# A change to a kernel

A Trainium2 kernel in raw Bass. Each change is traced through the code before it is run; then its result is given, and at the end why.

## The inputs

From the reference program:

~~~python
D_MODEL = 1024
BATCH = 1
SEQ = 256
DEPTH = 1
DEC_BATCH = 8
DEC_SEQ = 8
PAST_LEN = 2048
PAGE_SIZE = 128
MIX_WIDTH = D_MODEL
ATTN_WIDTH = MIX_WIDTH // 2
CONV_CH = MIX_WIDTH - ATTN_WIDTH
N_HEADS = 8
HEAD_DIM = ATTN_WIDTH // N_HEADS
MOBA_BLOCK = 256
MOBA_TOPK = 3
Q_CHUNK = 32
CONV_K = 31
GN_GROUPS = 8
D_FF = ((8 * D_MODEL // 3 + 255) // 256) * 256
DEEPNORM_ALPHA = (2.0 * DEPTH) ** 0.25
DEEPNORM_BETA = (8.0 * DEPTH) ** -0.25
LN_EPS = 1e-5
NEG_INF = -1e30
kernel_name = 'hymba_moba_conformer_macaron_decoder_step'
_drawn_inputs = setup_inputs
def setup_inputs(seed: int = 0) -> dict:
    key = jax.random.key(seed)
    ks = jax.random.split(key, 32)
    n_pages = PAST_LEN // PAGE_SIZE
    n_pool = (DEC_BATCH * n_pages * 5) // 4
    f32 = jnp.float32
    def nrm(k, shape, s):
        return jax.random.normal(k, shape, f32) * s
    w_in = nrm(ks[8], (DEPTH, D_MODEL, 3 * ATTN_WIDTH + 2 * CONV_CH), D_MODEL ** -0.5)
    w_in = w_in.at[:, :, 2 * ATTN_WIDTH:3 * ATTN_WIDTH].multiply(DEEPNORM_BETA)
    page_table = jax.random.permutation(ks[5], n_pool)[:DEC_BATCH * n_pages].reshape(DEC_BATCH, n_pages).astype(jnp.int32)
    return {
        'x_prompt': nrm(ks[0], (BATCH, SEQ, D_MODEL), 1.0),
        'x_sample': nrm(ks[1], (DEC_BATCH, DEC_SEQ, D_MODEL), 1.0),
        'cache_k': nrm(ks[2], (DEPTH, n_pool, N_HEADS, PAGE_SIZE, HEAD_DIM), 1.0),
        'cache_v': nrm(ks[3], (DEPTH, n_pool, N_HEADS, PAGE_SIZE, HEAD_DIM), 1.0),
        'state_conv': nrm(ks[4], (DEPTH, DEC_BATCH, CONV_K - 1, CONV_CH), 1.0),
        'page_table': page_table,
        'c_prompt': nrm(ks[6], (BATCH, D_MODEL), 1.0),
        'c_sample': nrm(ks[7], (DEC_BATCH, D_MODEL), 1.0),
        'w_ada': nrm(ks[9], (DEPTH, D_MODEL, 9 * D_MODEL), D_MODEL ** -0.5),
        'b_ada': nrm(ks[10], (DEPTH, 9 * D_MODEL), 0.02),
        'ffn1_wg': nrm(ks[11], (DEPTH, D_MODEL, D_FF), D_MODEL ** -0.5),
        'ffn1_wu': nrm(ks[12], (DEPTH, D_MODEL, D_FF), D_MODEL ** -0.5),
        'ffn1_wd': nrm(ks[13], (DEPTH, D_FF, D_MODEL), D_FF ** -0.5 * DEEPNORM_BETA),
        'w_in': w_in,
        'w_dw': nrm(ks[14], (DEPTH, CONV_K, CONV_CH), CONV_K ** -0.5),
        'b_dw': nrm(ks[15], (DEPTH, CONV_CH), 0.02),
        'gn_g': 1.0 + nrm(ks[16], (DEPTH, CONV_CH), 0.05),
        'gn_b': nrm(ks[17], (DEPTH, CONV_CH), 0.02),
        'beta_attn': 1.0 + nrm(ks[18], (DEPTH, ATTN_WIDTH), 0.05),
        'beta_conv': 1.0 + nrm(ks[19], (DEPTH, CONV_CH), 0.05),
        'w_out': nrm(ks[20], (DEPTH, MIX_WIDTH, D_MODEL), MIX_WIDTH ** -0.5 * DEEPNORM_BETA),
        'ffn2_wg': nrm(ks[21], (DEPTH, D_MODEL, D_FF), D_MODEL ** -0.5),
        'ffn2_wu': nrm(ks[22], (DEPTH, D_MODEL, D_FF), D_MODEL ** -0.5),
        'ffn2_wd': nrm(ks[23], (DEPTH, D_FF, D_MODEL), D_FF ** -0.5 * DEEPNORM_BETA),
        'ln_g': 1.0 + nrm(ks[24], (DEPTH, 3, D_MODEL), 0.05),
        'ln_b': nrm(ks[25], (DEPTH, 3, D_MODEL), 0.02),
    }
def setup_inputs(seed=0):
    import zlib
    import numpy as np
    out = dict(_drawn_inputs(seed))
    spreads = {}
    factors = {'b_dw': 8.0, 'gn_g': 7.606, 'gn_b': 22.089, 'beta_attn': 64.0, 'beta_conv': 8.0}
    for name, (base, spread) in spreads.items():
        noise = np.random.default_rng([zlib.crc32(name.encode()), seed]).standard_normal(out[name].shape)
        drawn = base * np.exp(spread * noise) if base else spread * noise
        out[name] = __import__('jax').numpy.asarray(drawn.astype(out[name].dtype))
    for name, factor in factors.items():
        out[name] = (out[name] * factor).astype(out[name].dtype)
    return out
~~~

## The kernel

This version passes the check below. Parts that the changes do not touch are left out, as marked.

~~~python
from contextlib import ExitStack
import numpy as np
import concourse.bass as bass
from concourse import mybir
F32 = mybir.dt.float32
F32R = mybir.dt.float32r
I32 = mybir.dt.int32
U32 = mybir.dt.uint32
ALU = mybir.AluOpType
ACT = mybir.ActivationFunctionType
AX = mybir.AxisListType.X
AXY = mybir.AxisListType.XY
P = 128
D = 1024
NCH = D // P
SEQ = 256
DB, DT = 8, 8
NS = DB * DT
T = SEQ + NS
NH, HD = 8, 64
AW = NH * HD
NHP = AW // P
CC = 512
NCC = CC // P
# ... lines 25 to 35 left out
UC = 256
RING = 4
UMAX = NCH * UC
CB = ST + SEQ + DB * (ST + DT)
SB = ST + DT
QG = 32
C_ID, C_SEL, C_LN, C_GN, C_REL = 0, P, P + 16, 2 * P + 16, 3 * P + 16
C_POS = C_REL + 3 * P
C_OWN = C_POS + 4 * P
C_IOTA = C_OWN + 120
C_RC = C_IOTA + 8
C_M = C_RC + 8
C_EPS = C_M + 1
# ... lines 49 to 55 stand in the diff
    c[:, C_ID:C_ID + P] = np.eye(P)
    c[:, C_LN:C_LN + P] = 1.0 / D
    c[:, C_GN:C_GN + P] = (p[:, None] // 64 == p[None, :] // 64) / 64.0
    for at, q0, keys in ((0, 0, P), (P, P, 2 * P)):
        rel = np.arange(keys)[None, :] - (q0 + p[:, None])
        c[:, C_REL + at:C_REL + at + keys] = np.where(rel <= 0, rel, -3e34)
    for r in range(9):
        c[r::QG, C_SEL + r] = 1.0
    col = np.arange(P)
    wide = np.arange(4 * P)
# ... lines 66 to 68 left out
    key = np.arange(120) - 56
    ok = (key[None, :] >= 0) & (key[None, :] <= t[:, None]) & (r[:, None] == h[:, None] % 2)
    c[:, C_OWN:C_OWN + 120] = np.where(ok, m[:, None] * (key[None, :] - t[:, None]), NEG)
    c[:, C_IOTA:C_IOTA + 8] = np.arange(8)[None, :]
    c[:, C_RC:C_RC + 8] = m[:, None] * (BLK * np.arange(8)[None, :] - PAST + (r - t)[:, None])
    c[:, C_M] = m
    c[:, C_EPS] = EPS
    c[:, C_SUM:C_SUM + P] = (h[:, None] == h[None, :]) & (t[:, None] == t[None, :])
    c[:, C_SWAP:C_SWAP + P] = (h[:, None] == h[None, :]) & (t[:, None] == t[None, :]) & (r[:, None] != r[None, :])
    for e in range(2):
# ... lines 79 to 84 stand in the diff
KVN, KV_RING = 64, 8
ADAN = 9 * D // UC
ADA_DN = ADAN - 6
FOLD = 32
ADA_ORDER = [0, 4, 1, 5, 2, 6, 3, 7]
# ... lines 90 to 94 left out
def down_size(u):
    return DN_CHUNKS[u % 3] * UC
# ... lines 97 to 106 left out
def head_turned(slot):
    return head_scored(slot - 2)
def head_done(slot):
    return head_scored(slot - 3)
MIX_ORDER = [4, 5, 6, 7, 0, 1, 2, 3]
# ... lines 112 to 118 stand in the diff
    return max((n for n in range(kvi) if kv_slot(n) == kv_slot(kvi)), default=None)
def keys_at(j, k):
    return (0, 8, 24, 40)[j] + k
def values_at(j, k):
    return (16, 32, 48, 56)[j] + k
def kv_chunk(kvi):
    for j in range(4):
        if 0 <= kvi - keys_at(j, 0) < 8:
            return "k", j, kvi - keys_at(j, 0)
        if 0 <= kvi - values_at(j, 0) < 8:
            return "v", j, kvi - values_at(j, 0)
SLOTS = 2
def slot_w(phase, u):
    if phase[0] == WIN[0]:
        return u % 3
    if phase[0] == WOUT[0]:
# ... lines 135 to 146 left out
def build(nc, i, o):
    es = ExitStack()
    with es:
        def sb(name, shape, dt=F32, stack=es):
            return stack.enter_context(nc.sbuf_tensor(name, shape, dt))
        def sem(name):
            return es.enter_context(nc.semaphore(name))
        bank = es.enter_context(nc.psum_tensor("bank", [P, 8, 512], F32))
        con = sb("con", [P, C_N])
        xT = sb("xT", [P, NCH, T])
        yT = sb("yT", [P, NCH, T])
        mh = sb("mh", [P, NCH, T], F32R)
        with ExitStack() as scope:
            s_even = sb("s_even", [P, NCH * T], F32, scope)
        ml = sb("ml", [P, NCH, T], F32R)
# ... lines 162 to 172 left out
        par2 = sb("par2", [P, 20])
        dwT = sb("dwT", [P, TAPS * NCC])
        fold_g = sb("fold_g", [P, 2, NCH, 9])
        fold_b = sb("fold_b", [P, 2, NCH, 9])
        cT = sb("cT", [P, NCH, QG])
        pages = sb("pages", [1, DB * NPG], I32)
        tmp = sb("tmp", [P, 4, T])
        rows = sb("rows", [P, 2, UC])
        with ExitStack() as scope:
            hh = sb("hh", [P, NF, T], F32R, scope)
            hl = sb("hl", [P, NF, T], F32R, scope)
# ... lines 184 to 188 left out
        with ExitStack() as scope:
            uT = sb("uT", [P, 12, T], F32, scope)
            cbuf = sb("cbuf", [P, NCC, CB], F32, scope)
            s_odd = sb("s_odd", [P, 2, PAST // 2 + NS], F32, scope)
            pT = sb("pT", [P, 2 * NBLK * P], F32, scope)
# ... lines 194 to 200 stand in the diff
            gate = sb("gate", [P, 2, 8], F32, scope)
            gmax = sb("gmax", [P, 2, 8], F32, scope)
            gidx = sb("gidx", [P, 2, 8], U32, scope)
            gidf = sb("gidf", [P, 2, 8], F32, scope)
            hit = sb("hit", [P, 2, 8, 3], F32, scope)
            ebase = sb("ebase", [P, 2, 8], F32, scope)
            bmax = sb("bmax", [P, 2, 2, 9], F32, scope)
            nmax = sb("nmax", [P, 2], F32, scope)
            ebias = sb("ebias", [P, 2], F32, scope)
            rt = sb("rt", [P, 2], F32, scope)
            ri = sb("ri", [P, 2, 2], F32, scope)
            ps_ = sb("ps_", [P, 3, 3 * P], F32, scope)
# ... lines 213 to 218 stand in the diff
        ksam = sflat[0:NS, 768:768 + AW]
        cout = sflat[0:ST, 1280:1280 + CC]
        ppT = pT[:, 0:768].rearrange("p (a c) -> p a c", a=2)
        ktok = pT[:, 1024:2048].rearrange("p (g c) -> p g c", g=2)
        csam = tmp[:, :, :].rearrange("p a t -> p (a t)")[0:NS, 2 * T:2 * T + CC]
        def squares(q):
            return tmp[:, 2 * q:2 * q + 2, :] if q < 2 else uT[:, 4 + 2 * q:6 + 2 * q, :]
        gsam = rows[:, 0, :].rearrange("p (c k) -> p c k", c=NCC)
# ... lines 227 to 230 left out
        def landed(phase, u):
            return araw[:, u, :] if phase is WOUT and u < 2 else raw[:, (phase[1] + u) % RING, :]
        def kv_raw(kvi):
            k = kv_slot(kvi)
            return raw[:, k, :] if k < RING else (araw, kvw)[k // 2 - 2][:, k % 2, :]
# ... lines 236 to 241 left out
        gnones = con[:, C_GN:C_GN + P]
        ld_c, c_t, ld_ident = sem("ld_c"), sem("c_t"), sem("ld_ident")
        ld_con, ld_par, ld_x, ld_pages, ld_state = sem("ld_con"), sem("ld_par"), sem("ld_x"), sem("ld_pages"), sem("ld_state")
        raw_in = [sem(f"raw_in{k}") for k in range(RING)]
        kv_in = [sem(f"kv_in{k}") for k in range(KV_RING)]
        w_hi, w_lo, w_used, ada_used = sem("w_hi"), sem("w_lo"), sem("w_used"), sem("ada_used")
        ada_in = [sem("ada_in0"), sem("ada_in1")]
        wo_in = [sem("wo_in0"), sem("wo_in1")]
        par_t, x_t, c_zero, c_silu, par_ready, x_in = (sem(n) for n in ("par_t", "x_t", "c_zero", "c_silu", "par_ready", "x_in"))
        ada_row, ada_t, ada_out = (sem(n) for n in ("ada_row", "ada_t", "ada_out"))
        m_ready, mh_ready, ml_ready, ax_ready, y_ready = (sem(n) for n in ("m_ready", "mh_ready", "ml_ready", "ax_ready", "y_ready"))
        mean_ready, yc_ready, sq_ready, sqsum_ready, var_ready, std_ready, xn_ready, x_ready = (
            sem(n) for n in ("mean_ready", "yc_ready", "sq_ready", "sqsum_ready", "var_ready", "std_ready", "xn_ready", "x_ready"))
        g_ready = [sem("g_ready1"), sem("g_ready2")]
        silu_ready = [sem("silu_ready1"), sem("silu_ready2")]
        u_ready = [sem("u_ready1"), sem("u_ready2")]
        h_ready = [sem("h_ready1"), sem("h_ready2")]
        hh_ready = [sem("hh_ready1"), sem("hh_ready2")]
        hl_ready = [sem("hl_ready1"), sem("hl_ready2")]
        n_ready = sem("n_ready")
        dve_step, act_step, pool_step = sem("dve_step"), sem("act_step"), sem("pool_step")
        win_mm, sig_ready, glu_ready, u_out = (sem(n) for n in ("win_mm", "sig_ready", "glu_ready", "u_out"))
        tok_t, tok_out, st_t, st_in, gl_t, gl_out = (sem(n) for n in ("tok_t", "tok_out", "st_t", "st_in", "gl_t", "gl_out"))
        pad_ready, conv_ready = sem("pad_ready"), sem("conv_ready")
        ps_mm, ps_ready, pmax_ready, pexp, pp_ready, pp_t, pp_out, pv_mm, pv_out = (
            sem(n) for n in ("ps_mm", "ps_ready", "pmax_ready", "pexp", "pp_ready", "pp_t", "pp_out", "pv_mm", "pv_out"))
        q_zero, q_ready = sem("q_zero"), sem("q_ready")
        gs_copy, gsum_ready, gate_mm, nmax_ready, swap_mm, rsum_mm, ri_ready = (
            sem(n) for n in ("gs_copy", "gsum_ready", "gate_mm", "nmax_ready", "swap_mm", "rsum_mm", "ri_ready"))
        kt_ready, kt_low, kt_high, k_used, s_evac, own_ready, eb_ready, ex_ready, pt_ready, pt_evac, v_used, av_evac = (
            sem(n) for n in ("kt_ready", "kt_low", "kt_high", "k_used", "s_evac", "own_ready", "eb_ready", "ex_ready",
                             "pt_ready", "pt_evac", "v_used", "av_evac"))
        acc_ready, acc_evac, at_mm = sem("acc_ready"), sem("acc_evac"), sem("at_mm")
# ... lines 275 to 280 stand in the diff
        stored_early, stored_conv = sem("stored_early"), sem("stored_conv")
        N_EARLY = 2 + DB + 1
        X_AT = 1
        def mod_chunks(u):
            return range(u - 2, u) if u and u % 2 == 0 else ()
# ... lines 286 to 301 left out
        def load_pages(eng, cache, kvi, page, xs=range(4)):
            slot = kv_raw(kvi)
            for x in xs:
                src = i["cache_" + cache][0][bass.ds(page[2 * x], 1)]
                if cache == "k":
                    eng.dma_start(slot[:, 512 * x:512 * x + 512], src.rearrange("a h (g r) d -> (a h g) (r d)", r=8)).then_inc(kv_in[kv_slot(kvi)], 16)
                else:
                    eng.dma_start(slot[x:P:4, :].rearrange("p (h f) -> p h f", h=NH),
                                  src.rearrange("a h (g r) d -> g (a h) (r d)", r=4)).then_inc(kv_in[kv_slot(kvi)], 16)
        @block.sync
        def _(sp):
            sp.dma_start(con[:, 0:C_LN], i["consts"][:, 0:C_LN]).then_inc(ld_ident, 16)
            def slot_of(phase, u):
                return (phase[1] + u) % RING
            def load(phase, u, src, size, wait):
                if wait is not None:
                    sp.wait_ge(*wait)
                k = slot_of(phase, u)
                sp.dma_start(raw[:, k, 0:size].rearrange("p (k c) -> p k c", c=UC), src).then_inc(raw_in[k], 16)
# ... lines 321 to 324 left out
            def cols(w, c):
                return w[0].rearrange("(k p) c -> p k c", p=P)[:, :, c]
            def load_ada(a, a_):
                if a_ >= ADA0 + 2:
                    sp.wait_ge(ada_used, a - 1)
                sp.dma_start(araw[:, a_ % 2, :].rearrange("p (k c) -> p k c", c=UC), cols(i["w_ada"], bass.ds(UC * a, UC))).then_inc(ada_in[a_ % 2], 16)
            for u in range(ADA0):
                if u >= RING:
                    sp.wait_ge(ada_used, u - RING + 1)
                sp.dma_start(raw[:, u % RING, :].rearrange("p (k c) -> p k c", c=UC),
                             cols(i["w_ada"], slice(UC * ADA_ORDER[u], UC * ADA_ORDER[u] + UC))).then_inc(raw_in[u % RING], 16)
# ... lines 336 to 356 left out
            sp.dma_start(con[:, C_LN:C_N], i["consts"][:, C_LN:C_N]).then_inc(ld_con, 16)
# ... lines 358 to 374 left out
            def store_conv():
                sp.wait_ge(gl_out, 2)
                for b in range(DB):
                    sp.dma_start(o["conv_sample_new"][0, b, ST - DT:ST, :], csam[DT * b:DT * b + DT, :]).then_inc(stored_conv, 16)
# ... lines 379 to 384 left out
            for kvi in range(KVN):
# ... lines 386 to 388 left out
                before = kv_before(kvi)
                if before is not None:
                    cache_b, jb, kb = kv_chunk(before)
                    sp.wait_ge(*((kt_ready, 2 * (8 * jb + kb + 1)) if cache_b == "k" else (v_used, 8 * jb + kb + 1)))
                elif kvi < RING:
                    sp.wait_ge(w_lo, WIN[0] + WIN[2] - RING + kvi + 1)
                else:
                    sp.wait_ge(w_used, WIN[0] + (9, 9, 10, 8)[kvi - RING])
                load_pages(sp, cache, kvi, numbers[8 * (k % 4 // 2) + k % 2:], range(3 if cache == "v" and j < 3 else 4))
                if kvi == KV_RING + 3:
                    store_keys()
                if kvi == 4 * KV_RING:
                    store_conv()
                if kvi == KVN - RING - 1:
                    for u in range(2):
# ... lines 404 to 410 stand in the diff
            for n in range(6):
                half, tt = n // 3, n % 3
                w = P if tt < 2 else NS
                c = slice(512 * half, 512 * half + 512)
                sp.wait_ge(out_row, n + 1)
                dst = o["y_prompt"][0, P * tt:P * tt + P, c] if tt < 2 else o["y_sample"].rearrange("b t f -> (b t) f")[:, c]
                sp.dma_start(dst, yrow[0:w, tt, c]).then_inc(stored, 16)
            sp.wait_ge(stored, 16 * (1 + 6 + 2 + DB))
            sp.wait_ge(stored_conv, 16 * DB)
            sp.wait_ge(stored_early, 16 * N_EARLY)
        @block.gpsimd
        def _(pool):
            def y_sums(n):
                for q in range(1, NCH - 1):
# ... lines 425 to 427 left out
                    pool.tensor_tensor(tmp[:, 3, :], yT[:, 0, :] if q == 1 else tmp[:, 3, :], yT[:, q, :], ALU.add).then_inc(ysum_step, 1)
            def scale_x(n):
                pool.wait_ge(*((h_ready[0], 2) if n == 0 else (x_ready, 8 * n)))
                pool.tensor_scalar(xT[:, :, :], xT[:, :, :], ALPHA, None, ALU.mult).then_inc(ax_ready, 1)
# ... lines 432 to 436 left out
            pool.dma_start(prow[0:TAPS * NCC, 2, :], i["w_dw"].rearrange("o k (r f) -> (o k r) f", f=P)).then_inc(ld_par, 16)
# ... lines 438 to 457 left out
            steps = 0
            for c in range(1, NCC):
# ... lines 460 to 462 left out
                for k in range(TAPS):
# ... lines 464 to 467 left out
                    pool.tensor_scalar(to[:, SEQ:T].rearrange("p (b t) -> p b t", b=DB), sam[:, :, k:k + DT], w, *more).then_inc(pool_step, 1)
                    steps += 1
                    if k:
                        pool.wait_ge(pool_step, steps)
# ... lines 472 to 479 left out
        def _(act):
            def hi(phase, u, size=NCH * UC, more=0):
                k = (phase[1] + u) % RING
                if phase is WOUT and u < 2:
                    act.wait_ge(wo_in[u], 16)
                else:
                    act.wait_ge(raw_in[k], raw_count(phase, u) + 16 // RING * more)
                n = slot_before(phase, u) + 1
                if n > 0:
                    act.wait_ge(w_used, n + more)
                if phase is WIN and u == 2:
                    act.wait_ge(ada_used, ADAN)
                if phase is WOUT and u < 2:
                    act.wait_ge(k_used, 32)
                if phase is WOUT and u == 2:
                    act.wait_ge(w_lo, WOUT[0] + 1)
                act.copy(wh(slot_w(phase, u))[:, 0:size], landed(phase, u)[:, 0:size]).then_inc(w_hi, 1)
# ... lines 497 to 503 left out
            def ada_rows(a, a_, b=4):
# ... lines 505 to 507 left out
                act.copy(rows[:, a_ % 2, :], bank[:, b + a_ % 2, 0:UC]).then_inc(ada_row, 1)
            def split_m(u):
                for n in mod_chunks(u):
                    act.wait_ge(m_ready, n + 1)
                    act.copy(mh[:, n, :], yT[:, n, :]).then_inc(mh_ready, 1)
# ... lines 513 to 525 left out
            def up(ffn, phase, down):
                gr, sr, hr, hhr = g_ready[ffn], silu_ready[ffn], h_ready[ffn], hh_ready[ffn]
                def body(pair, pair_):
# ... lines 529 to 534 left out
                    for cc in range(2):
# ... lines 536 to 541 left out
                        act.activation(tmp[:, cc, :], bank[:, cc, 0:T], ACT.Silu).then_inc(sr, 1)
# ... lines 543 to 546 left out
                    for cc in range(2):
                        act.wait_ge(hr, 2 * pair + cc + 1)
                        act.copy(hh[:, bass.ds(2 * pair + cc, 1), :].rearrange("p a t -> p (a t)"), tmp[:, 2 + cc, :]).then_inc(hhr, 1)
# ... lines 550 to 552 left out
            def down(phase, nxt):
                for u in range(phase[2]):
# ... lines 555 to 558 left out
                    elif nxt is not None:
                        hi(nxt, u + SLOTS - phase[2])
            def norm(n):
                for q in range(4):
                    act.wait_ge(yc_ready, 4 * n + q + 1)
                    act.activation(squares(q), yT[:, 2 * q:2 * q + 2, :], ACT.Square).then_inc(sq_ready, 1)
                act.wait_ge(var_ready, n + 1)
# ... lines 566 to 572 stand in the diff
                                   bias=par1[:, 96 + 8 * n + q:97 + 8 * n + q]).then_inc(x_ready, 1)
            up(0, UP1, DN1)
            down(DN1, WIN)
            hi(WIN, 2)
            norm(0)
            def tokens_out(e):
# ... lines 579 to 581 left out
                act.copy(tok[:, :, f:f + 256], bank[:, 4, :].rearrange("p (g c) -> p g c", g=2)).then_inc(tok_out, 1)
                act.wait_ge(tok_t, 2 * e + 2)
                act.copy(sam[:, f:f + 256], bank[0:NS, 5, 0:256]).then_inc(tok_out, 1)
            def queries_spread():
                act.wait_ge(u_out, 12)
                act.wait_ge(q_zero, 2)
                for e in range(2):
                    act.copy(qo[64 * e:64 * e + 64, :, :, 24 * e:24 * e + DT].rearrange("p b m t -> p m b t"),
                             uT[64 * e:64 * e + 64, 0:NHP, SEQ:T].rearrange("p m (b t) -> p m b t", b=DB))
                for r in range(2):
                    for e in range(2):
                        at = 16 * e + 8 * r
# ... lines 594 to 596 left out
            def glu_rows():
                act.wait_ge(gl_t, 1)
                act.copy(cout, bank[0:ST, 6, :]).then_inc(gl_out, 1)
                act.wait_ge(gl_t, 2)
                act.copy(csam, bank[0:NS, 7, :]).then_inc(gl_out, 1)
# ... lines 602 to 607 left out
            def prompt_turned(h):
# ... lines 609 to 611 left out
                act.copy(ppT[:, h % 2, :], bank[:, 7, 0:384]).then_inc(pp_out, 1)
            def prompt_out(m):
                act.wait_ge(pv_mm, 2 * m + 2)
                act.copy(yT[:, m, 0:SEQ], bank[:, 5, 256:512]).then_inc(pv_out, 1)
            for u, b in enumerate(WIN_ORDER):
                for cc in range(2):
# ... lines 618 to 620 left out
                    src = bank[:, 2 * (u % 2) + cc, 0:T]
                    if c >= 16:
                        act.activation(yT[:, c - 16, :], src, ACT.Sigmoid).then_inc(sig_ready, 1)
                    elif c < 4:
                        act.mul(uT[:, c, :], src, HD ** -0.5).then_inc(u_out, 1)
                    elif c < 12:
                        act.copy(uT[:, c, :], src).then_inc(u_out, 1)
# ... lines 628 to 633 left out
                    if slot == STATE_AT:
                        for g in range(2):
                            act.wait_ge(st_t, g + 1)
                            act.copy(cbuf[:, :, ST + SEQ + 4 * g * SB:ST + SEQ + 4 * (g + 1) * SB].rearrange("p c (b k) -> p c b k", b=4)[:, :, :, 0:ST],
                                     bank[:, 4 + g, 0:480].rearrange("p (c b k) -> p c b k", c=NCC, b=4)).then_inc(st_in, 1)
# ... lines 639 to 644 left out
            def last_heads(k):
# ... lines 646 to 651 left out
                if k == 2:
                    act.wait_ge(glu_ready, NCC)
                    act.copy(gsam.rearrange("p c (b t) -> p c b t", b=DB),
                             cbuf[:, :, ST + SEQ:CB].rearrange("p c (b k) -> p c b k", b=DB)[:, :, :, ST:SB]).then_inc(gs_copy, 1)
# ... lines 656 to 658 left out
            def keys_low(j, between={}):
                def last_page(k, page):
                    kvi = values_at(j - 1, k)
# ... lines 662 to 664 left out
                for k in range(8):
# ... lines 666 to 671 left out
                    act.copy(kT_view(k, 0), bank_keys(0)).then_inc(kt_low, 1)
# ... lines 673 to 678 left out
            def probs(j):
                act.wait_ge(eb_ready, j + 1)
                s = s_two[j % 2]
                for b2 in range(2):
                    ins = act.activation(s[:, b2, :], s[:, b2, :], ACT.Exp, bias=ebias[:, b2:b2 + 1], accum_out=rt[:, b2:b2 + 1])
                ins.then_inc(ex_ready, 1)
            def acc_out(j):
                act.wait_ge(acc_ready, j + 1)
                act.wait_ge(ri_ready, j + 1)
                for b2 in range(2):
                    ins = act.mul(acc[:, b2, :], bank[:, 7, 256 * b2:256 * b2 + 256], ri[:, j % 2, b2:b2 + 1])
                ins.then_inc(acc_evac, 1)
            def probs_turned(j):
                for r in range(4):
                    act.wait_ge(pt_ready, 5 * j + r + 1)
                    act.copy(pT[:, 512 * r:512 * r + 512], bank[:, 4 + r % 2, :]).then_inc(pt_evac, 1)
                act.wait_ge(pt_ready, 5 * j + 5)
                act.copy(po[:, :], bank[0:NS, 6, 0:2 * P]).then_inc(pt_evac, 1)
            def attn_out(j):
# ... lines 698 to 703 stand in the diff
            act.wait_ge(stored_early, 16 * N_EARLY)
            probs_turned(0)
            for j in range(1, 4):
# ... lines 707 to 733 stand in the diff
            hi(UP2, 1)
            norm(1)
            up(1, UP2, DN2)
            down(DN2, None)
            norm(2)
        @block.vector
        def _(dve):
            step = [0]
            def link(ins):
                ins.then_inc(dve_step, 1)
                step[0] = step[0] + 1
                dve.wait_ge(dve_step, step[0])
# ... lines 746 to 752 stand in the diff
                                  ALU.subtract).then_inc(w_lo, 1)
            def lo_down(phase, u):
                lo(phase, u, down_size(u))
            dve.memset(cT[:, :, :], 0.0).then_inc(c_zero, 1)
            dve.wait_ge(par_t, 1)
            dve.tensor_copy(par1[:, :], bank[:, 1, 0:120]).then_inc(par_ready, 1)
            dve.tensor_copy(par2[:, :], bank[:, 1, 128:148])
# ... lines 760 to 762 left out
            link(dve.tensor_scalar(one, one, 1.0, None, ALU.add))
            def ada_turn(a, a_, b=6):
                dve.wait_ge(ada_t, a + 1)
                at = 2 * (ADA_ORDER[a] if isinstance(a, int) and a < len(ADA_ORDER) else a)
                dve.tensor_tensor(adaT[:, bass.ds(at, 2), :], bank[:, b + a_ % 2, 0:18].rearrange("p (c r) -> p c r", c=2),
                                  par1[:, bass.ds(at, 2)].unsqueeze(2).to_broadcast([P, 2, 9]), ALU.add).then_inc(ada_out, 1)
# ... lines 769 to 777 left out
            def modulate(sub, n):
# ... lines 779 to 782 left out
                dve.tensor_tensor(samples(y), samples(y), per_seq(sh), ALU.add).then_inc(m_ready, 1)
            def low(n, count, src=yT):
                dve.wait_ge(mh_ready, count)
                dve.tensor_tensor(ml[:, n, :], src[:, n, :], mh[:, n, :].bitcast(F32), ALU.subtract).then_inc(ml_ready, 1)
            def add_residual(sub, n, src, ready):
# ... lines 788 to 791 left out
                dve.tensor_tensor(samples(yT[:, n, :]), samples(yT[:, n, :]), samples(xT[:, n, :]), ALU.add).then_inc(y_ready, 1)
            def up(ffn, phase, down):
                sr, ur, hr, hhr, hlr = silu_ready[ffn], u_ready[ffn], h_ready[ffn], hh_ready[ffn], hl_ready[ffn]
                def body(pair, pair_):
# ... lines 796 to 804 left out
                    for cc in range(2):
# ... lines 806 to 809 left out
                        dve.tensor_tensor(tmp[:, 2 + cc, :], bank[:, 2 + cc, 0:T], tmp[:, cc, :], ALU.mult).then_inc(hr, 1)
# ... lines 811 to 813 left out
                    for cc in range(2):
                        dve.wait_ge(hhr, 2 * pair + cc + 1)
                        f = bass.ds(2 * pair + cc, 1)
                        dve.tensor_tensor(hl[:, f, :].rearrange("p a t -> p (a t)"), tmp[:, 2 + cc, :],
                                          hh[:, f, :].rearrange("p a t -> p (a t)").bitcast(F32), ALU.subtract).then_inc(hlr, 1)
# ... lines 819 to 835 left out
            def norm(n, meanwhile=lambda: None):
                dve.wait_ge(mean_ready, n + 1)
                dve.wait_ge(y_ready, 8 * (n + 1))
                for q in range(4):
                    y = yT[:, 2 * q:2 * q + 2, :]
                    dve.tensor_tensor(y, y, bank[:, 0:1, 0:T].to_broadcast([P, 2, T]), ALU.subtract).then_inc(yc_ready, 1)
# ... lines 842 to 849 left out
                def scale(q):
                    y = yT[:, q, :]
                    dve.tensor_tensor(y, y, tmp[:, 1, :], ALU.mult).then_inc(xn_ready, 1)
                scale(0)
                for q in range(NCH):
                    if q + 1 < NCH:
                        scale(q + 1)
                    if n < 2:
# ... lines 858 to 862 left out
                        dve.tensor_tensor(samples(m), samples(m), per_seq(b), ALU.add).then_inc(m_ready, 1)
# ... lines 864 to 901 left out
            def prompt_scores(h):
# ... lines 903 to 906 left out
                dve.scalar_tensor_tensor(sc, con[:, C_REL:C_REL + 384], 2.0 ** -(h + 1), bank[:, 6, 0:384], ALU.mult, ALU.add).then_inc(ps_ready, 1)
# ... lines 908 to 910 left out
            def prompt_probs(h):
# ... lines 912 to 914 left out
                dve.tensor_scalar(ps_[:, h % 3, P:3 * P], ps_[:, h % 3, P:3 * P], pr[:, h % 3, 1:2], None, ALU.mult).then_inc(pp_ready, 1)
            lo(WIN, 2)
            for u, b in enumerate(WIN_ORDER):
                for cc in range(2):
# ... lines 919 to 921 left out
                    if win_kind(u) == 1:
# ... lines 923 to 925 left out
                        src = bank[:, 2 * (u % 2) + cc, :]
                        dve.tensor_tensor(cbuf[:, c, ST:ST + SEQ], src[:, 0:SEQ], yT[:, c, 0:SEQ], ALU.mult)
                        dve.tensor_tensor(cbuf[:, c, ST + SEQ:CB].rearrange("p (b k) -> p b k", b=DB)[:, :, ST:SB],
                                          samples(src), samples(yT[:, c, :]), ALU.mult).then_inc(glu_ready, 1)
# ... lines 930 to 938 left out
            def score_chunk(j, g):
# ... lines 940 to 947 left out
                dve.scalar_tensor_tensor(sc, con[:, C_POS:C_POS + 512], con[:, C_M:C_M + 1], sbk, ALU.mult, ALU.add).then_inc(s_evac, 1)
# ... lines 949 to 998 left out
            def sums_ready(j):
                dve.wait_ge(rsum_mm, j + 1)
                dve.reciprocal(ri[:, j % 2, :], bank[:, 6, 320:322]).then_inc(ri_ready, 1)
# ... lines 1002 to 1010 left out
            for j in range(1, 4):
                if j > 1:
                    keys_high(j)
                score_chunk(j, 3)
                own_added(j)
                blocks_chosen(j)
# ... lines 1017 to 1049 stand in the diff
                    lo(WOUT, u + 2)
                elif u == 3:
                    lo(UP2, 0)
                for cc in range(2):
                    n = 2 * u + cc
                    add_residual(1, n, bank[:, 2 * (u % 2) + cc, :], (n_ready, 4 + u + 1) if cc == 0 else (w_used, WOUT[0] + u + 1))
            norm(1, lambda: lo(UP2, 1))
# ... lines 1057 to 1065 left out
        def _(pe):
# ... lines 1067 to 1069 left out
            def turn_params():
# ... lines 1071 to 1073 left out
                pe.transpose(bank[:, 1, 256:380], prow[0:TAPS * NCC, 2, :], ident[0:124, 0:124]).then_inc(par_t, 1)
# ... lines 1075 to 1122 left out
            def products(targets, parts, ready, start=True, stop=True):
                for n, (kk, h_, l_) in enumerate(parts):
                    ready(n)
                    for b, slot, cc, done in targets:
                        c = slice(UC * kk + P * cc, UC * kk + P * cc + P)
                        last = stop and n == len(parts) - 1
                        pe.matmul(bank[:, b, 0:T], wh(slot)[:, c], h_, start=start and n == 0, stop=False)
                        pe.matmul(bank[:, b, 0:T], wh(slot)[:, c], l_, start=False, stop=False)
                        ins = pe.matmul(bank[:, b, 0:T], wl(slot)[:, c], h_, start=False, stop=last)
                        if last:
                            ins.then_inc(done, 1)
            def m_parts(order):
                return [(kk, mh[:, kk, :], ml[:, kk, :]) for kk in order]
            def up(ffn, phase, ml0):
                gr, sr, ur, hr = g_ready[ffn], silu_ready[ffn], u_ready[ffn], h_ready[ffn]
                def body(pair, pair_):
                    if pair_ == 0 and ffn == 1:
                        pe.wait_ge(w_lo, phase[0] + 2)
                        products([(0, slot_w(phase, 0), 0, gr), (1, slot_w(phase, 0), 1, w_used), (2, slot_w(phase, 1), 0, ur)],
                                 m_parts(range(NCH)), lambda n: pe.wait_ge(ml_ready, ml0 + n + 1))
                        product(3, slot_w(phase, 1), 1, m_parts(range(NCH))).then_inc(w_used, 1)
                        return
                    for x in range(2):
                        u, u_ = 2 * pair + x, 2 * pair_ + x
                        pe.wait_ge(w_lo, phase[0] + u + 1)
                        if pair_ == 0 and x == 0:
                            products([(cc, slot_w(phase, u_), cc, (gr, w_used)[cc]) for cc in range(2)],
                                     m_parts(range(NCH)), lambda n: pe.wait_ge(ml_ready, ml0 + n + 1))
# ... lines 1151 to 1215 left out
            def turn_tokens(e):
                at = (8, 4)[e % 2] + 2 * (e // 2)
# ... lines 1218 to 1288 left out
            def turn_keys(j, k, half):
# ... lines 1290 to 1292 left out
                for x in range(4):
                    for q in range(2):
                        at = 512 * x + HD * (4 * q + 2 * half)
# ... lines 1296 to 1298 left out
            def scores(j, k):
# ... lines 1300 to 1304 left out
                if j == 0 and k == 2:
                    pe.wait_ge(pv_out, 4)
                if k % 2 == 0:
# ... lines 1308 to 1311 left out
                    elif j:
                        pe.wait_ge(pt_evac, 5 * j)
# ... lines 1314 to 1339 left out
            def parities(ready, count, matrix, at, src, n, done):
                pe.wait_ge(ready, count)
                pe.matmul(bank[:, 6, at:at + n], con[:, matrix:matrix + P], src, start=True, stop=True).then_inc(done, 1)
            def gate_sum(j):
                parities(gsum_ready, j + 1, C_SUM, 256, gsum[:, j % 2].rearrange("p b n -> p (b n)"), 16, gate_mm)
            def max_swap(j):
                parities(nmax_ready, j + 1, C_SWAP, 288, nmax[:, :], 2, swap_mm)
            def prob_sum(j):
                parities(ex_ready, j + 1, C_SUM, 320, rt[:, :], 2, rsum_mm)
            def pair_probs(j):
# ... lines 1350 to 1353 left out
                for r in range(4):
                    if r >= 2:
                        pe.wait_ge(pt_evac, 5 * j + r - 1)
                    for x in range(4):
                        at = 512 * (r % 2) + 256 * (x % 2) + 128 * (x // 2)
# ... lines 1359 to 1364 left out
            def pair_values(j, between):
                if j:
                    pe.wait_ge(av_evac, j)
                for k in range(8):
                    c, b2 = k % 4, k // 4
                    kvi = values_at(j, k)
                    raw_wait(kvi)
                    values = kv_raw(kvi).rearrange("p (h f) -> p h f", h=NH)
                    for i_ in range(2):
                        at = P * (8 * b2 + 2 * c + i_)
                        for g4 in range(NHP):
                            ins = pe.matmul(bank[QG * g4:QG * g4 + QG, 7, 256 * b2:256 * b2 + 256].rearrange("p (e f) -> p e f", e=2),
                                            pT[:, at + QG * g4:at + QG * g4 + QG], values[:, 2 * g4:2 * g4 + 2, P * i_:P * i_ + P],
                                            start=(c == 0 and i_ == 0), stop=False)
                    ins.then_inc(v_used, 1)
                    if k in between:
                        between[k]()
                    if c == 3:
                        for g4 in range(NHP):
                            diagonal = bank[QG * g4:QG * g4 + QG, 7, 256 * b2:256 * b2 + 256].rearrange("p (a d) -> p a d", a=4)[:, 0:4:3, :]
                            ins = pe.matmul(diagonal, po[:, P * b2 + QG * g4:P * b2 + QG * g4 + QG],
                                            vsam[:, P * g4:P * g4 + P].rearrange("k (e d) -> k e d", e=2), start=False, stop=True)
                ins.then_inc(acc_ready, 1)
            def attn_turn(j):
                pe.wait_ge(acc_evac, j + 1)
                for b2 in range(2):
                    for e in range(2):
                        for r in range(2):
                            at = C_TURN + QG * (2 * e + r)
                            ins = pe.matmul(bank[64 * e:64 * e + 64, 7, QG * b2:QG * b2 + QG], acc[:, b2, HD * (2 * e + r):HD * (2 * e + r) + HD],
                                            con[:, at:at + QG], start=r == 0, stop=r == 1)
# ... lines 1396 to 1400 left out
            pair_keys(1, {1: lambda: gate_sum(0), 3: lambda: max_swap(0), 6: lambda: prob_sum(0)})
            pair_probs(0)
            pe.wait_ge(pt_evac, 5)
            own_scores(1)
            def next_pair(j):
# ... lines 1406 to 1417 stand in the diff
                pe.wait_ge(conv_ready, NCC - 1)
                for c in range(NCC):
                    pe.matmul(bank[:, c, 0:T], gnones, yT[:, NCC + c, :], start=True, stop=True).then_inc(gm_mm, 1)
# ... lines 1421 to 1434 stand in the diff
                for cc in range(2):
                    pe.wait_ge(y_ready, 8 + 2 * (u - 2) + cc + 1)
                    ins = product(2 * (u % 2) + cc, slot_w(WOUT, u), cc, m_parts(MIX_ORDER))
                    ins.then_inc(n_ready if cc == 0 else w_used, 1)
# ... lines 1439 to 1460 left out
    arrays, ins, outs = {}, {}, {}
# ... lines 1462 to 1464 left out
        ins[name] = nc.dram_tensor(f"in_{name}", a.shape, mybir.dt.from_np(a.dtype), kind="ExternalInput").ap()
# ... lines 1466 to 1470 left out
~~~

## The check

Each version is built for the chip and then run in the instruction-level simulator with its race detector on. The run must end, and the outputs must be finite and agree with the reference within bounds. A version can fail by a data race, a semaphore race, a deadlock, NaN or inf, wrong values, a read of memory that it has not written, or a refusal by the build. The simulator fills memory that was never written with NaN and refuses most reads of bytes that still belong to an earlier tile. The race detector takes semaphore waits and drains, with what follows from them, as order. Queue order serves between TensorE's matmuls and transposes, except in the row-tile case below; on another engine it does not order a compute instruction's write after an earlier compute instruction's read, whatever the distance. It also counts as data races, when nothing orders them, two engines on one PSUM bank and 32-partition quadrant, reads included; two matmuls from different row tiles of one tiling mode into one bank and quadrant; and two Pool instructions in which different Q7 cores both read or both write the same 16 partitions, the cores being counted from each operand's start partition. A wait on an engine's compute instruction covers its earlier compute instructions. Most reads of SBUF or PSUM bytes last written under another tensor's name are refused, padding included.

## Change 1, to the kernel above

~~~diff
--- before.py
+++ after.py
@@ -49,7 +49,9 @@
 C_SUM = C_EPS + 1
 C_SWAP = C_SUM + P
 C_TURN = C_SWAP + P
-C_N = C_TURN + P
+C_GSUM = C_TURN + P
+C_GOUT = C_GSUM + QG
+C_N = C_GOUT + P
 def constants():
     c = np.zeros((P, C_N), np.float32)
     p = np.arange(P)
@@ -79,6 +81,8 @@
         for r_ in range(2):
             at = C_TURN + QG * (2 * e + r_)
             c[:, at:at + QG] = ((h[:, None] == 2 * (col[None, :QG] // 8) + e) & (r[:, None] == r_) & (t[:, None] == col[None, :QG] % 8))
+    c[:, C_GSUM:C_GSUM + 2] = (p[:, None] // 64 == np.arange(2)[None, :]) / 64.0
+    c[:, C_GOUT:C_GOUT + P] = p[:, None] % QG == col[None, :] // 64
     return c
 UP1, DN1, WIN, WOUT, UP2, DN2 = (0, 8, 22), (22, 30, 12), (34, 42, 10), (44, 50, 4), (48, 54, 22), (70, 76, 12)
 ADA0 = 8
@@ -112,7 +116,7 @@
 def raw_count(phase, u):
     return 16 * ((phase[1] + u) // RING + 1)
 def kv_slot(kvi):
-    return kvi % (KV_RING if kvi < KVN - 8 else RING)
+    return kvi % KV_RING if kvi < KVN - 8 else (0, 1, 2, 3, 6, 7, 2, 3)[kvi - KVN + 8]
 def kv_turn(kvi):
     return sum(kv_slot(n) == kv_slot(kvi) for n in range(kvi))
 def kv_before(kvi):
@@ -194,7 +198,6 @@
             po = sb("po", [NS, 2 * P], F32, scope)
             qb = sb("qb", [P, DB, NH, QG], F32, scope)
             qo = sb("qo", [P, DB, NHP, QG], F32, scope)
-            acc = sb("acc", [P, 2, 2 * P], F32, scope)
             vtok = sb("vtok", [P, 2, AW], F32, scope)
             vsam = sb("vsam", [NS, AW], F32, scope)
             gsum = sb("gsum", [P, 2, 2, 8], F32, scope)
@@ -213,6 +216,7 @@
             pm = sb("pm", [P, 3, 2], F32, scope)
             pz = sb("pz", [P, 3, 2], F32, scope)
             pr = sb("pr", [P, 3, 2], F32, scope)
+        acc = ps_[:, 0:2, 0:2 * P]
         s_two = (s_even[:, 0:PAST + 2 * NS].rearrange("p (b c) -> p b c", b=2), s_odd[:, :, :])
         sflat = s_odd[:, :, :].rearrange("p b c -> p (b c)")
         strow = pT[0:4 * ST, 0:2 * CC].rearrange("p (g c) -> p g c", g=2)
@@ -275,6 +279,7 @@
         conv_prompt, conv_sample = sem("conv_prompt"), sem("conv_sample")
         gm_mm, gc_ready, gq_ready, gv_mm, gs_ready, gx_ready, gy_ready = (
             sem(n) for n in ("gm_mm", "gc_ready", "gq_ready", "gv_mm", "gs_ready", "gx_ready", "gy_ready"))
+        gr_ready, ge_mm = sem("gr_ready"), sem("ge_mm")
         ysum_step = sem("ysum_step")
         fold_step, fold_ready = sem("fold_step"), sem("fold_ready")
         out_t, out_row, stored = sem("out_t"), sem("out_row"), sem("stored")
@@ -404,7 +409,7 @@
                         sp.wait_ge(v_used, 16 + 5 + u)
                         sp.dma_start(araw[:, u, :].rearrange("p (k c) -> p k c", c=UC), cols(i["w_out"], slice(UC * u, UC * u + UC))).then_inc(wo_in[u], 16)
             for u in range(2, WOUT[2]):
-                load(WOUT, u, cols(i["w_out"], slice(UC * u, UC * u + UC)), NCH * UC, (v_used, 24 + 3 + u))
+                load(WOUT, u, cols(i["w_out"], slice(UC * u, UC * u + UC)), NCH * UC, (v_used, 24 + u - 1))
             load_up(UP2, 1)
             store_values()
             load_down(DN2, 1)
@@ -566,7 +571,7 @@
                 act.activation(tmp[:, 0, :], bank[:, 1, 0:T], ACT.Sqrt, bias=con[:, C_EPS:C_EPS + 1]).then_inc(std_ready, 1)
                 for q in range(NCH):
                     if n < 2:
-                        act.wait_ge(m_ready, 8 * (1 + 2 * n) + q + 1)
+                        act.wait_ge(m_ready, 8 * (1 + n) + q + 1)
                         act.copy(mh[:, q, :], uT[:, q, :]).then_inc(mh_ready, 1)
                     act.wait_ge(xn_ready, 8 * n + q + 1)
                     act.activation(xT[:, q, :], yT[:, q, :], ACT.Identity, scale=par1[:, 72 + 8 * n + q:73 + 8 * n + q],
@@ -698,6 +703,11 @@
                 act.wait_ge(at_mm, j + 1)
                 act.copy(yT[:, 0:NHP, SEQ + 2 * DT * j:SEQ + 2 * DT * (j + 1)].rearrange("p m (b t) -> p m b t", b=2),
                          bank[:, 7, 0:NS].rearrange("p (b m t) -> p m b t", b=2, m=NHP)).then_inc(av_evac, 1)
+            def group_squares():
+                act.wait_ge(stored_conv, 16 * DB)
+                for c in range(NCC):
+                    act.wait_ge(gc_ready, c + 1)
+                    act.activation(tmp[:, c, :], yT[:, NCC + c, :], ACT.Square).then_inc(gq_ready, 1)
             act.wait_ge(ld_pages, 16)
             keys_low(0, {k: lambda k=k: last_heads(k) for k in range(4)})
             keys_low(1, {5: lambda: probs(0)})
@@ -707,27 +717,27 @@
                 if j > 1:
                     keys_low(j)
                 probs(j)
+                if j == 3:
+                    group_squares()
                 acc_out(j - 1)
                 probs_turned(j)
                 attn_out(j - 1)
-            act.wait_ge(stored_conv, 16 * DB)
-            for c in range(NCC):
-                act.wait_ge(gc_ready, c + 1)
-                act.activation(tmp[:, c, :], yT[:, NCC + c, :], ACT.Square).then_inc(gq_ready, 1)
-            for c in range(NCC):
-                act.wait_ge(gv_mm, c + 1)
-                act.activation(tmp[:, c, :], bank[:, c, 0:T], ACT.Sqrt, bias=con[:, C_EPS:C_EPS + 1]).then_inc(gs_ready, 1)
+            act.wait_ge(gv_mm, 1)
+            act.activation(tmp[:, 0, :], bank[:, 0, 0:T], ACT.Sqrt, bias=con[:, C_EPS:C_EPS + 1]).then_inc(gs_ready, 1)
+            hi(WOUT, 0)
+            act.wait_ge(ge_mm, NCC)
             for c in range(NCC):
                 act.wait_ge(gx_ready, c + 1)
                 act.activation(tmp[:, c, :], yT[:, NCC + c, :], ACT.Silu, scale=par2[:, 4 + c:5 + c], bias=par2[:, 8 + c:9 + c]).then_inc(gy_ready, 1)
-            for n, c in enumerate(MIX_ORDER):
-                act.wait_ge(m_ready, 16 + n + 1)
-                act.copy(mh[:, c, :], yT[:, c, :]).then_inc(mh_ready, 1)
-                if n == NCC - 1:
-                    hi(WOUT, 0)
-                    hi(WOUT, 1)
-                    acc_out(3)
-                    attn_out(3)
+                act.wait_ge(gy_ready, c + 1)
+                act.mul(mh[:, NCC + c, :], tmp[:, c, :], par2[:, 16 + c:17 + c]).then_inc(mh_ready, 1)
+            hi(WOUT, 1)
+            acc_out(3)
+            attn_out(3)
+            act.wait_ge(av_evac, 4)
+            act.wait_ge(pv_out, 4)
+            for c in range(NHP):
+                act.mul(mh[:, c, :], yT[:, c, :], par2[:, 12 + c:13 + c]).then_inc(mh_ready, 1)
             hi(WOUT, 2)
             hi(WOUT, 3)
             hi(UP2, 0)
@@ -746,7 +756,7 @@
             def lo(phase, u, size=NCH * UC, more=0):
                 dve.wait_ge(w_hi, phase[0] + u + 1 + more)
                 if phase is WOUT and u < 2:
-                    dve.wait_ge(v_used, 24)
+                    dve.wait_ge(v_used, 24 + 5 + u)
                 if phase is WOUT and u == 2:
                     dve.wait_ge(w_lo, WOUT[0] + 2)
                 dve.tensor_tensor(wl(slot_w(phase, u))[:, 0:size], landed(phase, u)[:, 0:size], wh(slot_w(phase, u))[:, 0:size].bitcast(F32),
@@ -1017,33 +1027,30 @@
                 for b2 in range(2):
                     blocks_added(j, b2)
                 bias_ready(j)
+                if j == 3:
+                    for c in range(NCC):
+                        dve.wait_ge(gm_mm, c + 1)
+                        y = yT[:, NCC + c, :]
+                        dve.tensor_tensor(y, y, bank[:, c, 0:T], ALU.subtract).then_inc(gc_ready, 1)
                 sums_ready(j)
                 if j < 3:
                     conv_taps(taps[j], taps[j + 1])
+            dve.wait_ge(gs_ready, 1)
+            dve.reciprocal(tmp[:, 1, :], tmp[:, 0, :]).then_inc(gr_ready, 1)
             for c in range(NCC):
-                dve.wait_ge(gm_mm, c + 1)
+                dve.wait_ge(ge_mm, c + 1)
                 y = yT[:, NCC + c, :]
-                dve.tensor_tensor(y, y, bank[:, c, 0:T], ALU.subtract).then_inc(gc_ready, 1)
+                dve.tensor_tensor(y, y, bank[:, c, 0:T], ALU.mult).then_inc(gx_ready, 1)
+            def low_mix(n, src, at):
+                c = MIX_ORDER[n]
+                dve.wait_ge(mh_ready, 16 + n + 1)
+                dve.scalar_tensor_tensor(ml[:, c, :], src, par2[:, at:at + 1], mh[:, c, :].bitcast(F32), ALU.mult, ALU.subtract).then_inc(ml_ready, 1)
+            lo(WOUT, 0)
             for c in range(NCC):
-                dve.wait_ge(gs_ready, c + 1)
-                y = yT[:, NCC + c, :]
-                link(dve.reciprocal(tmp[:, c, :], tmp[:, c, :]))
-                dve.tensor_tensor(y, y, tmp[:, c, :], ALU.mult).then_inc(gx_ready, 1)
-            for c in range(NCC):
-                dve.wait_ge(gy_ready, c + 1)
-                dve.tensor_scalar(yT[:, NCC + c, :], tmp[:, c, :], par2[:, 16 + c:17 + c], None, ALU.mult).then_inc(m_ready, 1)
-                if c:
-                    low(NCC + c - 1, 16 + c)
-            low(7, 16 + NCC)
-            lo(WOUT, 0)
+                low_mix(c, tmp[:, c, :], 16 + c)
             lo(WOUT, 1)
-            dve.wait_ge(av_evac, 4)
-            dve.wait_ge(pv_out, 4)
             for c in range(NHP):
-                dve.tensor_scalar(yT[:, c, :], yT[:, c, :], par2[:, 12 + c:13 + c], None, ALU.mult).then_inc(m_ready, 1)
-                if c:
-                    low(c - 1, 16 + NCC + c)
-            low(NHP - 1, 24)
+                low_mix(NCC + c, yT[:, c, :], 12 + c)
             dve.wait_ge(ax_ready, 2)
             for u in range(WOUT[2]):
                 if u < 2:
@@ -1406,12 +1413,14 @@
                 if j > 1:
                     pair_keys(j)
                     pe.wait_ge(pt_evac, 5 * j)
-                pair_values(j - 1, {0: lambda: gate_sum(j), 2: lambda: max_swap(j), 5: lambda: prob_sum(j)})
+                steps = {0: lambda: gate_sum(j), 2: lambda: max_swap(j), 5: lambda: prob_sum(j)}
+                if j == 3:
+                    steps[3] = group_means
+                pair_values(j - 1, steps)
+                if j == 3:
+                    group_variances()
                 pair_probs(j)
                 attn_turn(j - 1)
-            for j in range(1, 4):
-                next_pair(j)
-            pe.wait_ge(pt_evac, 20)
             def group_means():
                 pe.wait_ge(conv_prompt, TAPS)
                 pe.wait_ge(conv_sample, TAPS)
@@ -1421,14 +1430,25 @@
             def group_variances():
                 for c in range(NCC):
                     pe.wait_ge(gq_ready, c + 1)
-                    pe.matmul(bank[:, c, 0:T], gnones, tmp[:, c, :], start=True, stop=True).then_inc(gv_mm, 1)
+                    ins = pe.matmul(bank[QG * c:QG * c + QG, 0, 0:T], con[:, C_GSUM:C_GSUM + QG], tmp[:, c, :], start=True, stop=True)
+                ins.then_inc(gv_mm, 1)
+            def group_scales():
+                pe.wait_ge(gr_ready, 1)
+                for c in range(NCC):
+                    pe.matmul(bank[:, c, 0:T], con[QG * c:QG * c + QG, C_GOUT:C_GOUT + P], tmp[QG * c:QG * c + QG, 1, :],
+                              start=True, stop=True).then_inc(ge_mm, 1)
+            for j in range(1, 4):
+                next_pair(j)
+            pe.wait_ge(pt_evac, 20)
             first = [(2 * u + cc, slot_w(WOUT, u), cc, (n_ready, w_used)[cc]) for u in range(2) for cc in range(2)]
-            def conv_half(u):
+            def conv_half(u, c0, c1):
                 pe.wait_ge(w_lo, WOUT[0] + u + 1)
-                products(first[2 * u:2 * u + 2], m_parts(MIX_ORDER[:NCC]), lambda n: pe.wait_ge(ml_ready, 16 + n + 1), stop=False)
-            pair_values(3, {0: group_means, 2: group_variances, 6: lambda: conv_half(0)})
-            conv_half(1)
+                products(first[2 * u:2 * u + 2], m_parts(MIX_ORDER[c0:c1]), lambda n: pe.wait_ge(ml_ready, 16 + c0 + n + 1),
+                         start=c0 == 0, stop=False)
+            pair_values(3, {2: group_scales, 6: lambda: conv_half(0, 0, NCC)})
+            conv_half(1, 0, 2)
             attn_turn(3)
+            conv_half(1, 2, NCC)
             products(first, m_parts(MIX_ORDER[NCC:]), lambda n: pe.wait_ge(ml_ready, 16 + NCC + n + 1), start=False)
             for u in range(2, WOUT[2]):
                 pe.wait_ge(w_lo, WOUT[0] + u + 1)
~~~

### Trace

1. Hunks in diff order.
   - Constants: adds `C_GSUM` (32 columns) and `C_GOUT` (128).
   - `kv_slot`: last eight chunks go to 0,1,2,3,6,7,2,3.
   - `acc`: own tensor removed, now a view of `ps_`.
   - Semaphores: `gr_ready`, `ge_mm` added.
   - SP: WOUT 2 and 3 wait `v_used` 25 and 26.
   - `norm`: `m_ready` count becomes `8 * (1 + n)`.
   - ACT: squares move into j=3; one Sqrt; mix scaling moves to ACT and writes `mh`.
   - DVE: `lo(WOUT,0/1)` waits 29/30; centring moves into j=3; one reciprocal; `low_mix`.
   - PE: means move into pair 2's values, variances right after those values; `group_scales` added; `conv_half` split.

2. Constants. `C_GSUM` column g averages 64 partitions, so variance g of chunk c lands in partition 32c+g; columns 2..31 are zero, giving sqrt(eps), which is finite. `C_GOUT` row p selects columns with `col//64 == p%32`, so chunk c returns its two values. All columns arrive through `C_LN:C_N` before use. Values hold.

3. Variances in bank 0. Four K=128 matmuls go to partitions 32c..32c+31, each its own quadrant, so the Trainium skill's PSUM zero-region rule (bank times written quadrants) keeps their `start=True` apart. Does DVE still read bank 0? `gq_ready` 1 follows `gc_ready` 1, whose instruction read bank 0. `gv_mm` comes from the last matmul and covers the earlier reads of `tmp`. Closed.

4. `group_scales`. Row tiles c=0..3 write banks 0..3, a different bank each, so no two row tiles share a bank. Bank 0 was read by Sqrt, then `gs_ready`, reciprocal, `gr_ready`: ordered. Silu overwrites `tmp` only after `ge_mm` 4. `conv_half(0,...)` rewrites banks 0 and 1 only after `ml_ready` 17, which comes from a DVE compute instruction later than the DVE reads that raise `gx_ready`, and so covers them. Closed.

5. Deadlock at j=3. PE: gate 0, swap 2, means 3, sum 5, variances. Means need the taps, the last of DVE's issued at j=2, and Pool's through `conv_ready`. DVE centres after `bias_ready(3)`; ACT runs `probs(3)`, then the squares; `prob_sum(3)` needs only `ex_ready` 4. `acc_out(2)` follows and needs `sums_ready` from before. `stored_conv` comes from kvi 32. No cycle.

6. Slots. kvi 60 waits 54 (`v_used` 23), 61 waits 55 (24), 62 waits 58 (27), 63 waits 59 (28). WOUT 2 and 3 take ring slots (50+2)%4=0 and 1, last used by kvi 56 and 57, `v_used` 25 and 26: 24+u-1 matches. Ring slots 2 and 3 stay for 62 and 63; the next load there comes later with its own wait. Slots 6 and 7 are `kvw`, freed at 29 and 30, which `lo(WOUT,0)` and `lo(WOUT,1)` now wait for. PE reaches k=5 before `conv_half(0)` at k=6, so DVE is not stuck.

7. Counts. `m_ready` loses the eight mix increments, so norm 1 starts at 16 = 8*(1+1), and norm 0 at 8. `mh_ready` still gets eight more from 16, in order 4..7 then 0..3, matching `MIX_ORDER` in `low_mix`. ACT waits `av_evac` 4 and `pv_out` 4 in place of DVE. `ml` shares bytes with `s_even`; its last reader, `pair_probs(2)`, precedes the variances on PE. Closed.

8. `acc` over `ps_[:, 0:2, 0:256]`. The last prompt heads in those slots are 6 and 7. `scores(0,2)` needs `pv_out` 4, so both were turned before `acc_out(0)`. Same tensor name, so no padding question. Closed.

9. Removing `acc` also moves every later tensor of the scope down 2048 bytes. What does it move onto? Offsets in the second scope: `uT` 15360; `cbuf` 4*590*4=9440, to 24800; `s_odd` 8704, to 33504; `pT` 8192, to 41696; `po` 1024, to 42720; `qb` 8192, to 50912; `qo` 4096, to 55008. Earlier `acc` filled 55008..57056 and `vtok` began at 57056. Now `vtok` begins at 55008.

10. The first scope, `hh` then `hl`, starts at the same base if the left-out lines 184 to 188 allocate nothing lasting. With NF=22, each is 22*320*4=28160 bytes, so `hl` ends at 56320. Earlier `vtok` lay wholly above it; now 55008..56320 is shared: the tail of `hl` chunk 20 (53760..55040) and all of chunk 21 (55040..56320) lie on `vtok` group 0.

11. Who still reads `vtok` in UP2? SP calls `store_values()` after `load_up(UP2, 1)`; its body is left out. The final total `16 * (1 + 6 + 2 + DB)` on `stored` leaves 2+DB transfers beside the six output rows, which fits two `vtok` groups and DB pieces of `vsam`. Keys and conv rows go through `stored_early`, which ACT waits for. No printed ACT or DVE line waits on `stored` before UP2 writes `hl`; the printed wait for that write is only `hhr`, an ACT semaphore.

12. Can the store be ordered otherwise? SP issues it after the UP2 loads, and the mere issue of a later SP instruction does not show it complete: the Trainium skill's DMA page gives the full completion count as order. The last pair writes `hl[:, 20:22, :]`, so a DMA read and a DVE write of the same bytes appear unordered. Some `up` lines are left out, yet before the change `hl` met no late-stored tensor and needed no such wait.

13. Space. `con` grows 640 bytes and the larger second scope loses 2048; no growth.

14. Weighing. Arithmetic, counts, banks and the wait graph close. The fault met is the shifted `vtok` under `hl` while its store may be in flight. It rests on stack placement and on left-out lines, so it is likely rather than certain. If a hidden wait or allocation separates them, the riskiest new access is `acc` over `ps_`, closed by `pv_out` 4. The forecast is a data race.

Verdict before the run: it fails with a data race (chance of passing: 42 in 100).

### Result

The version passed the check. It also gave the right result on a Trainium2 chip.

## Why change 1 passed

A near version failed with a data race:

~~~text
RaceCondition: Single-core race (core 0)
WRITE(tmp) without proper synchronization with prior op READ(tmp) which is PE instruction #3733, but this WRITE is only synchronized with PE instructions through #3732.
Prior Instruction I-9411 :  PE Matmult out=[dt.float32@bank_set+1024:[[4096, 128], [1, 320]]] in=[dt.float32@tmp_set+82240:[[1280, 32], [1, 320]], dt.float32@con_set+128442:[[1978, 32], [1, 128]]] start_tensor_calc=True stop_tensor_calc=True tile_size=(32, 128) tile_position=(64, 0)  update:S[ge_mm]++1
[cut]
~~~

From that version to this one:

~~~diff
--- before.py
+++ after.py
@@ -726,4 +726,5 @@
             act.activation(tmp[:, 0, :], bank[:, 0, 0:T], ACT.Sqrt, bias=con[:, C_EPS:C_EPS + 1]).then_inc(gs_ready, 1)
             hi(WOUT, 0)
+            act.wait_ge(ge_mm, NCC)
             for c in range(NCC):
                 act.wait_ge(gx_ready, c + 1)
~~~

The tightest place is `tmp[:, 1, :]`. All four `group_scales` matmuls read it, each in its own 32 partitions: `tmp[QG * c:QG * c + QG, 1, :]`. ACT's Silu for c=1 overwrites all its partitions. `gx_ready` 2 proves only that DVE passed `ge_mm` 2, so the matmuls for c=2 and c=3 may still be reading. `act.wait_ge(ge_mm, NCC)` makes ACT pass all four before the first Silu.

The near version lacks only that line, and its message fits. The prior read starts at `tmp_set+82240`, which is 64*1280+320: partition 64, row 1. With `bank_set+1024` and `tile_position=(64, 0)` this is c=2, I-9411, PE #3733. The write is ordered only through #3732, the c=1 matmul. The message does not name the writer; the c=1 Silu is the likely one.

The deciding rule is the stated check: semaphore waits, with what follows from them, count as order. The Trainium skill likewise describes engines as running in parallel and synchronising only through semaphores. The near version on a chip: not run. The four matmuls use different row tiles but banks 0 to 3, which closes the row-tile conflict. This version passed the simulator and, separately, gave the right result on a chip.

The trace in hindsight. The forecast was wrong. Step 12 went wrong: it concluded "appear unordered" for the `vtok` store and the late `hl` writes. The printed sizes do give the offsets of steps 9 and 10, but the overlap also needs an equal base, and step 10 made that conditional on left-out lines. Step 12 then used "needed no such wait" as evidence that no ordering exists. An unneeded wait is not an absent wait, and neither `store_values` nor the full wait list of `up` is printed. The run shows no unordered overlap, without showing which assumption failed. The printed code supported an open question there, not a data race as the verdict. Step 11 also slips twice. The total `16 * (1 + 6 + 2 + DB)` leaves 1+2+DB transfers beside the six output rows, not 2+DB. The conv rows of the printed `store_conv` go through `stored_conv`, not `stored_early`.

Step 4 held the decisive fact, "Silu overwrites `tmp` only after `ge_mm` 4", but passed over why `gx_ready` falls short. Reading `tmp[QG * c:QG * c + QG, 1, :]` beside the Silu output `tmp[:, c, :]` shows the hazard at c=1. Step 14 named `acc` over `ps_` as the riskiest new access instead. The `vtok` fault named by the trace did not show in the passing version.

To carry over. When one buffer row becomes the shared input of several matmuls and a later per-chunk loop reuses that row, check that the first overwrite waits for the last matmul, not just for the chunk of the same index. A suspected overlap that depends on unseen allocations and waits should stay an open question.
